# A change to a kernel

A Trainium2 kernel in Tile. Each change is traced through the code before it is run; then its result is given, and at the end why.

## The reference

~~~python
import math
import jax, jax.numpy as jnp
from jax import lax
import numpy as np
D_MODEL = 1024
BATCH = 1
SEQ = 512
DEPTH = 2
N_MIXERS = 2
N_HEADS = 16
HEAD_DIM = D_MODEL // N_HEADS
Q_BLOCK = 128
SSM_GROUP = 16
N_GROUPS = D_MODEL // SSM_GROUP
STATE = 64
D_FF = ((8 * D_MODEL // 3 + 127) // 128) * 128
CONV_W = 3
N_ATTN = (DEPTH + 1) // 2
N_SSM = DEPTH // 2
EPS = 1e-6
DT_MIN = 1e-3
DT_MAX = 1e-1
kernel_name = "hybrid_stickbreak_s5_convffn_adaln"
def rms_norm(x, g):
    xf = x.astype(jnp.float32)
    y = xf * lax.rsqrt(jnp.mean(xf * xf, axis=-1, keepdims=True) + EPS)
    return (y * g.astype(jnp.float32)).astype(x.dtype)
def modulate(h, shift, scale):
    return h * (1 + scale[:, None, :]) + shift[:, None, :]
def stick_breaking_attention(h, w_qkv, w_o):
    b, s, d = h.shape
    q, k, v = jnp.split(h @ w_qkv, 3, axis=-1)
    to_heads = lambda t: t.reshape(b, s, N_HEADS, HEAD_DIM).transpose(0, 2, 1, 3)
    q, k, v = to_heads(q), to_heads(k), to_heads(v)
    kf = k.astype(jnp.float32)
    vf = v.astype(jnp.float32)
    n_blk = s // Q_BLOCK
    qb = q.reshape(b, N_HEADS, n_blk, Q_BLOCK, HEAD_DIM).transpose(2, 0, 1, 3, 4)
    key_pos = jnp.arange(s)
    scale = HEAD_DIM ** -0.5
    def block(args):
        q_blk, blk_idx = args
        q_pos = blk_idx * Q_BLOCK + jnp.arange(Q_BLOCK)
        z = jnp.einsum('bhqd,bhkd->bhqk', q_blk.astype(jnp.float32), kf) * scale
        mask = key_pos[None, :] < q_pos[:, None]
        log_beta = jax.nn.log_sigmoid(z)
        log_1mb = jnp.where(mask, jax.nn.log_sigmoid(-z), 0.0)
        suffix = lax.cumsum(log_1mb, axis=3, reverse=True) - log_1mb
        w = jnp.where(mask, jnp.exp(log_beta + suffix), 0.0)
        o = jnp.einsum('bhqk,bhkd->bhqd', w, vf)
        return o.astype(h.dtype)
    o = lax.map(block, (qb, jnp.arange(n_blk)))
    o = o.transpose(1, 0, 3, 2, 4).reshape(b, s, d)
    return o @ w_o
def s5_ssm(h, w_in, a_re, a_im, log_dt, b_re, b_im, c_re, c_im, d_skip, w_glu, b_glu, w_o):
    b, s, d = h.shape
    u = h @ w_in
    uf = u.astype(jnp.float32)
    ug = uf.reshape(b, s, N_GROUPS, SSM_GROUP)
    lam = lax.complex(a_re.astype(jnp.float32), a_im.astype(jnp.float32))
    dt = jnp.exp(log_dt.astype(jnp.float32))[:, None]
    lam_bar = jnp.exp(lam * dt)
    b_mat = lax.complex(b_re.astype(jnp.float32), b_im.astype(jnp.float32))
    b_bar = ((lam_bar - 1) / lam)[..., None] * b_mat
    bu = jnp.einsum('gph,bsgh->bsgp', b_bar, ug.astype(jnp.complex64))
    a_seq = jnp.broadcast_to(lam_bar, (1, s, N_GROUPS, STATE))
    def combine(e1, e2):
        a1, x1 = e1
        a2, x2 = e2
        return a2 * a1, a2 * x1 + x2
    _, states = lax.associative_scan(combine, (a_seq, bu), axis=1)
    c_mat = lax.complex(c_re.astype(jnp.float32), c_im.astype(jnp.float32))
    y = jnp.einsum('ghp,bsgp->bsgh', c_mat, states).real.reshape(b, s, d)
    y = (y + d_skip.astype(jnp.float32) * uf).astype(h.dtype)
    z = jax.nn.gelu(y)
    g = z * jax.nn.sigmoid(z @ w_glu + b_glu)
    return g @ w_o
def conv_ffn(h, w_up, conv_w, conv_b, w_down):
    up = h @ w_up
    up = lax.conv_general_dilated(
        up, conv_w[:, None, :], window_strides=(1,), padding=[(CONV_W - 1, 0)],
        dimension_numbers=('NWC', 'WIO', 'NWC'), feature_group_count=2 * D_FF) + conv_b
    gate, val = jnp.split(up, 2, axis=-1)
    return (jax.nn.silu(gate) * val) @ w_down
def setup_inputs(seed: int = 0) -> dict:
    key = jax.random.key(seed)
    ks = iter(jax.random.split(key, 40))
    nrm = lambda shape, std: jax.random.normal(next(ks), shape, jnp.float32) * std
    D, G, P, H, F = D_MODEL, N_GROUPS, STATE, SSM_GROUP, D_FF
    n_idx = jnp.arange(P, dtype=jnp.float32)
    inp = {}
    inp["x"] = nrm((BATCH, SEQ, D), 1.0)
    inp["c"] = nrm((BATCH, D), 1.0)
    inp["norm_mix"] = 1.0 + nrm((DEPTH, D), 0.02)
    inp["norm_ffn"] = 1.0 + nrm((DEPTH, D), 0.02)
    inp["w_mod"] = nrm((DEPTH, D, 6 * D), 0.5 * D ** -0.5)
    inp["b_mod"] = nrm((DEPTH, 6 * D), 0.02)
    inp["w_qkv"] = nrm((N_ATTN, D, 3 * D), D ** -0.5)
    inp["w_o_attn"] = nrm((N_ATTN, D, D), D ** -0.5)
    inp["w_in_ssm"] = nrm((N_SSM, D, D), D ** -0.5)
    inp["a_re"] = -0.5 + nrm((N_SSM, G, P), 0.01)
    inp["a_im"] = math.pi * n_idx + nrm((N_SSM, G, P), 0.01)
    inp["log_dt"] = jax.random.uniform(next(ks), (N_SSM, G), jnp.float32,
                                       math.log(DT_MIN), math.log(DT_MAX))
    inp["b_re"] = nrm((N_SSM, G, P, H), (2 * H) ** -0.5)
    inp["b_im"] = nrm((N_SSM, G, P, H), (2 * H) ** -0.5)
    inp["c_re"] = nrm((N_SSM, G, H, P), (2 * P) ** -0.5 * 4.0)
    inp["c_im"] = nrm((N_SSM, G, H, P), (2 * P) ** -0.5 * 4.0)
    inp["d_skip"] = nrm((N_SSM, D), 1.0)
    inp["w_glu"] = nrm((N_SSM, D, D), D ** -0.5)
    inp["b_glu"] = nrm((N_SSM, D), 0.02)
    inp["w_o_ssm"] = nrm((N_SSM, D, D), D ** -0.5)
    inp["w_up"] = nrm((DEPTH, D, 2 * F), D ** -0.5)
    inp["conv_w"] = nrm((DEPTH, CONV_W, 2 * F), CONV_W ** -0.5)
    inp["conv_b"] = nrm((DEPTH, 2 * F), 0.02)
    inp["w_down"] = nrm((DEPTH, F, D), F ** -0.5)
    inp["norm_out"] = 1.0 + nrm((D,), 0.02)
    inp["w_fin"] = nrm((D, 2 * D), 0.5 * D ** -0.5)
    inp["b_fin"] = nrm((2 * D,), 0.02)
    return inp
def reference(x, c, norm_mix, norm_ffn, w_mod, b_mod, w_qkv, w_o_attn, w_in_ssm,
              a_re, a_im, log_dt, b_re, b_im, c_re, c_im, d_skip, w_glu, b_glu, w_o_ssm,
              w_up, conv_w, conv_b, w_down, norm_out, w_fin, b_fin):
    c_act = jax.nn.silu(c)
    for i in range(DEPTH):
        mod = c_act @ w_mod[i] + b_mod[i]
        sh1, sc1, g1, sh2, sc2, g2 = jnp.split(mod, 6, axis=-1)
        h = modulate(rms_norm(x, norm_mix[i]), sh1, sc1)
        j = i // N_MIXERS
        if i % N_MIXERS == 0:
            y = stick_breaking_attention(h, w_qkv[j], w_o_attn[j])
        else:
            y = s5_ssm(h, w_in_ssm[j], a_re[j], a_im[j], log_dt[j], b_re[j], b_im[j],
                       c_re[j], c_im[j], d_skip[j], w_glu[j], b_glu[j], w_o_ssm[j])
        x = x + g1[:, None, :] * y
        h = modulate(rms_norm(x, norm_ffn[i]), sh2, sc2)
        x = x + g2[:, None, :] * conv_ffn(h, w_up[i], conv_w[i], conv_b[i], w_down[i])
    fin = c_act @ w_fin + b_fin
    sh, sc = jnp.split(fin, 2, axis=-1)
    return modulate(rms_norm(x, norm_out), sh, sc)
_drawn_inputs = setup_inputs
def setup_inputs(seed=0):
    import zlib
    import numpy as np
    out = dict(_drawn_inputs(seed))
    spreads = {}
    factors = {'norm_mix': 8.0,
     'norm_ffn': 7.087,
     'a_re': 64.0,
     'b_im': 2.688,
     'c_im': 2.677,
     'b_glu': 64.0,
     'conv_b': 7.45,
     'norm_out': 8.333,
     'b_re': 2.978,
     'c_re': 2.949,
     'b_fin': 2.902}
    for name, (base, spread) in spreads.items():
        noise = np.random.default_rng([zlib.crc32(name.encode()), seed]).standard_normal(out[name].shape)
        drawn = base * np.exp(spread * noise) if base else spread * noise
        out[name] = __import__('jax').numpy.asarray(drawn.astype(out[name].dtype))
    for name, factor in factors.items():
        out[name] = (out[name] * factor).astype(out[name].dtype)
    return out
~~~

## The kernel

This version passes the check below. Parts that the changes do not touch are left out, as marked.

~~~python
import math
from contextlib import ExitStack
import concourse.bass as bass
import concourse.tile as tile
from concourse import mybir
F32 = mybir.dt.float32
F32R = mybir.dt.float32r
BF16 = mybir.dt.bfloat16
I32 = mybir.dt.int32
AF = mybir.ActivationFunctionType
ALU = mybir.AluOpType
PSUM = bass.MemoryType.PSUM
DRAM = bass.MemoryType.DRAM
P = 128
T = 512
D = 1024
KD = D // P
F = 2816
NF = F // P
NH = 16
HD = 64
NG = 64
NPAIR = NG // 2
CH = 8
NC = T // CH
EPS = 1e-6
# ... lines 27 to 37 left out
def trunk(tc, I, out, tap=lambda *a: None):
    with ExitStack() as ctx:
        _trunk(ctx, tc, I, out, tap)
def _trunk(ctx, tc, I, out, tap):
    nc = tc.nc
    V, S, G, PE, SP = nc.vector, nc.scalar, nc.gpsimd, nc.tensor, nc.sync
    def pool(name, bufs=1, **kw):
# ... lines 45 to 49 left out
    np_ = pool("np")
    mm = pool("mm", 6, space=PSUM)
    aux = pool("aux", 2, space=PSUM)
    dram = pool("dram", space=DRAM)
    def bank(p=None, name="ps"):
        p = p or mm
        return p.tile([P, 512], F32, tag="b", name=name)
    x = [xp.tile([P, T], F32, tag=f"x{k}", name=f"x{k}") for k in range(KD)]
    small = cp.tile([P, NSMALL], F32, tag="small", name="small")
    consts = cp.tile([P, 272], F32, tag="consts", name="consts")
    gctx = ExitStack()
# ... lines 61 to 71 stand in the diff
    ones = cp.tile([P, P], F32, tag="ones", name="ones")
    V.memset(ones, 1.0)
    epst = cp.tile([P, 1], F32, tag="epst", name="epst")
    V.memset(epst, EPS)
    identb = cp.tile([P, P], BF16, tag="identb", name="identb")
    maskb = cp.tile([P, P], BF16, tag="maskb", name="maskb")
    V.tensor_copy(identb, ident)
    V.tensor_copy(maskb, maskf)
    S.activation(cact, cact, AF.Silu)
# ... lines 81 to 83 left out
    def load_w(src, n=D, l_eng=None, name="w"):
        raw = wp.tile([P, D], F32, tag="wraw", bufs=3, name=name + "_r")
        wh = wp.tile([P, D], F32R, tag="wH", bufs=NW, name=name + "_h")
        wl = wp.tile([P, D], F32R, tag="wL", bufs=NW, name=name + "_l")
        SP.dma_start(raw[:, :n], src)
        S.activation(wh[:, :n], raw[:, :n], AF.Copy)
        (l_eng or V).tensor_tensor(wl[:, :n], raw[:, :n], wh[:, :n].bitcast(F32), ALU.subtract)
        return wh, wl
    def mm3(ps, lhs, rhs, start, stop):
        (ah, al), (bh, bl) = lhs, rhs
        PE.matmul(ps, ah, bh, start=start, stop=False)
        PE.matmul(ps, ah, bl, start=False, stop=False)
        PE.matmul(ps, al, bh, start=False, stop=stop)
    def wk(w, k):
        return w[0][:, k * P:(k + 1) * P], w[1][:, k * P:(k + 1) * P]
# ... lines 99 to 108 stand in the diff
    def mcol(l, v, j):
        return l * 48 + v * 8 + j
    bgq = []
    for l, v in [(0, 2), (0, 3), (0, 4), (0, 5)] + [(1, v) for v in range(6)] + [(2, 0), (2, 1)]:
        for j in range(KD):
            bgq.append((mcol(l, v, j), None))
        bgq.append((None, mcol(l, v, 0)))
    def bg(n):
        while n > 0 and bgq:
            c, f = bgq.pop(0)
            if c is None:
                gemv_fin(f)
            else:
                gemv_step(c)
                n -= 1
        if bgq and bgq[0][0] is None:
            gemv_fin(bgq.pop(0)[1])
    def scale_of(name, l, base):
        a = cp.tile([P, KD], F32, tag=f"A{name}{l}", name=f"A{name}{l}")
        V.scalar_tensor_tensor(a, mod[:, base:base + KD], 1.0, sm(name, l * KD), ALU.add, ALU.mult)
        return a
    HALF = (slice(0, T // 2), slice(T // 2, T))
    FULL = slice(0, T)
    def new_acc():
        return np_.tile([P, T], F32, tag="acc", bufs=1, name="acc")
    def acc_sq(acc, k, cr=FULL):
# ... lines 135 to 203 stand in the diff
            w = load_w(wsrc(mt), n=n, name=f"{nm}{mt}")
            ps = bank(name=f"{nm}{mt}")
            run(ps, w, FULL)
# ... lines 207 to 220 stand in the diff
            fp = fc.enter_context(tc.tile_pool(name=f"ffn{l}", bufs=1, reuse_waits="tile"))
            def up_w(i, s):
                r = (l * 2 * NF + 2 * i + s) * P
                return load_w(I["w_up"][r:r + P, :], name=f"up{l}_{i}_{s}"), bank(name=f"up{l}_{i}_{s}")
            def conv(i, s, ps):
                mt = s * NF + i
                ca = fp.tile([P, T], F32, tag=f"ca{s}", bufs=2, name=f"ca{s}")
                cw = _OFF["conv_w"] + l * 3 * 2 * NF + mt
                cb = _OFF["conv_b"] + l * 2 * NF + mt
# ... lines 230 to 234 left out
            def glu(i, j, cg, cv):
# ... lines 236 to 240 left out
                S.activation(gh, m, AF.Copy)
                V.tensor_tensor(gl, m, gh.bitcast(F32), ALU.subtract)
                return gh, gl
            i0 = 0
            step = None
            for gi, gn in enumerate((8, 8, 6)):
                gs = []
                i = i0
                if gi == 0:
# ... lines 250 to 256 stand in the diff
                        gs.append(glu(q, q, *(conv(q, s, hd[2 * q + s][3]) for s in range(2))))
                    i = 2
                    step = prep(fc) if prep else (lambda: None)
                for i in range(i, i0 + gn):
                    av = []
                    for s in range(2):
                        w, ps = up_w(i, s)
                        for k in range(KD):
                            mm3(ps, wk(w, k), (h[0][k], h[1][k]), k == 0, k == KD - 1)
                        av.append(conv(i, s, ps))
                    gs.append(glu(i, i - i0, *av))
                    bg(3)
                    step()
# ... lines 270 to 297 stand in the diff
                    mm3(vb[i], (h[0][k][:, tt * P:(tt + 1) * P], h[1][k][:, tt * P:(tt + 1) * P]),
                        (w[0][:, nb * 512:(nb + 1) * 512], w[1][:, nb * 512:(nb + 1) * 512]), k == 0, k == KD - 1)
            vn = ap.tile([P, 4, D], F32, tag="vn", name="vn")
            for i in range(8):
                nb, tt = divmod(i, 4)
                dst = vn[:, tt, nb * 512:(nb + 1) * 512]
                if i % 2:
                    V.tensor_copy(dst, vb[i])
                else:
                    S.activation(dst, vb[i], AF.Copy)
            tap("vn", vn)
            scale = HD ** -0.5
            oT = [None] * 8
# ... lines 311 to 317 stand in the diff
                    t = ap.tile([P, T], F32, tag=nm, bufs=2, name=f"{nm}T{pr}")
                    if s:
                        V.tensor_copy(t, ps)
                    else:
                        S.activation(t, ps, AF.Copy)
                    r.append(t)
                return r
            def att(pr, qT, kT):
                w = [[None] * 4 for _ in range(2)]
                for i in range(4):
                    n = (i + 1) * P
                    zs = []
                    for h2 in range(2):
                        r = slice(h2 * HD, (h2 + 1) * HD)
                        z = bank(aux, f"z{pr}_{i}_{h2}")
                        PE.matmul(z[:, :n], qT[r, i * P:(i + 1) * P], kT[r, :n], start=True, stop=False)
                        zs.append(z)
# ... lines 335 to 342 stand in the diff
                        V.tensor_tensor_scan(om[:, :n][:, ::-1], om[:, :n][:, ::-1], om[:, :n][:, ::-1], 1.0, ALU.mult, ALU.bypass)
                        G.tensor_tensor(be[:, :n], be[:, :n], om[:, 1:n + 1], ALU.mult)
                        w[h2][i] = be
                wT = [[None] * 3 for _ in range(2)]
                for gi, js in enumerate(((0,), (1,), (2, 3))):
                    for h2 in range(2):
                        pt = bank(name=f"t{pr}_{h2}_{gi}")
# ... lines 350 to 361 left out
                for j in range(4):
                    for h2 in range(2):
                        src = wT[h2][min(j, 2)]
                        src = src[:, 256:384] if j == 3 else src[:, :T - j * P]
                        hd = (2 * pr + h2) * HD
                        PE.matmul(po[h2 * HD:(h2 + 1) * HD, j * P:], vn[:, j, hd:hd + HD], src, start=j == 0, stop=j == 3)
                o = ap.tile([P, T], F32, tag=f"o{pr}", name=f"oT{pr}")
                S.activation(o, po, AF.Copy)
                tap(f"o{pr}", o)
                oT[pr] = o
            qk = proj(0)
            for pr in range(8):
# ... lines 374 to 390 stand in the diff
        E = G
        def v32(tag, n=NPAIR, dt=F32, bufs=1):
            return pp.tile([P, n], dt, tag=tag, bufs=bufs, name=tag)
        def expo(dst, src, tg):
            xx, k, r, p = (v32(f"e{q}") for q in range(4))
            ki = v32("eki", dt=I32)
            MAGIC = 12582912.0
            V.tensor_scalar(xx, src, -87.0, 88.0, ALU.max, ALU.min)
            V.tensor_scalar(k, xx, 1.4426950408889634, MAGIC, ALU.mult, ALU.add)
# ... lines 400 to 409 left out
        def gen():
# ... lines 411 to 432 left out
            def cmul(orr, oi, ar, ai, br, bi, t1, t2, e=E):
                e.tensor_tensor(t1, ar, br, ALU.mult)
                e.tensor_tensor(t2, ai, bi, ALU.mult)
                e.tensor_tensor(orr, t1, t2, ALU.subtract)
                e.tensor_tensor(t1, ar, bi, ALU.mult)
                e.tensor_tensor(t2, ai, br, ALU.mult)
                e.tensor_tensor(oi, t1, t2, ALU.add)
            pw = pp.tile([P, 2, 9, NPAIR], F32, tag="pw", name="pw")
# ... lines 441 to 448 left out
            def sq(d, sr, si_):
# ... lines 450 to 475 left out
            pt_ = tc1.enter_context(tc.tile_pool(name="prept", bufs=1, reuse_waits="tile"))
            HP = NPAIR // 2
            for hb in range(2):
                ps_ = slice(hb * HP, (hb + 1) * HP)
                tb = pt_.tile([P, 2, HP, NC], F32, tag="tb", name="tb")
                tt = pt_.tile([P, 2, HP, 32], F32, tag="tt", name="tt")
# ... lines 482 to 494 left out
                E.tensor_scalar(ns, tb[:, 1], -1.0, 0.0, ALU.mult, ALU.add)
                put(2, ns)
                rho = pt_.tile([P, HP, NC], F32, tag="rho", name="rho")
                E.memset(rho[:, :, 0:1], 0.0)
                E.tensor_copy(rho[:, :, 1:], mag[:, ps_].rearrange("p (q o) -> p q o", o=1).to_broadcast([P, HP, NC - 1]))
                put(3, rho)
                yield
# ... lines 502 to 509 stand in the diff
                for q, nm in enumerate(("b_re", "b_im", "c_re", "c_im")):
                    SP.dma_start(bc[:, q, :, :].rearrange("p a b -> p (a b)"), I[nm][:, bi * 64:(bi + 1) * 64])
                def br(ap, n):
                    return ap.rearrange("p (q o) -> p q o", o=1).to_broadcast([P, 4, n])
                bb = pb.tile([P, 2, 4, 16], F32, tag="bb", bufs=2, name="bb")
                t1 = pb.tile([P, 4 * 144], F32, tag="t1", name="t1")
                t2 = pb.tile([P, 4 * 144], F32, tag="t2", name="t2")
# ... lines 517 to 535 stand in the diff
                    return v.rearrange("p q (a o) -> p q a o", o=1).to_broadcast([P, 4, 9, 16])
                def cv(ri):
                    return bc[:, 2 + ri].rearrange("p q (o h) -> p q o h", o=1).to_broadcast([P, 4, 9, 16])
                E.tensor_tensor(v4(t1, 9), cv(0), cpv(0), ALU.mult)
                E.tensor_tensor(v4(t2, 9), cv(1), cpv(1), ALU.mult)
                E.tensor_tensor(cl[:, 0], v4(t1, 9), v4(t2, 9), ALU.subtract)
                E.tensor_tensor(v4(t1, 9), cv(0), cpv(1), ALU.mult)
                E.tensor_tensor(v4(t2, 9), cv(1), cpv(0), ALU.mult)
                E.tensor_tensor(v4(t1, 9), v4(t1, 9), v4(t2, 9), ALU.add)
                E.tensor_scalar(cl[:, 1], v4(t1, 9), -1.0, 0.0, ALU.mult, ALU.add)
                SP.dma_start(sC[bi].rearrange("p r n -> p (r n)"), cl.rearrange("p r q a h -> p (r q a h)"))
                yield
                bt = pb.tile([P, 2, 512], F32, tag="bt", name="bt")
# ... lines 549 to 555 stand in the diff
                bd = pb.tile([P, 2, 4, 32], F32, tag="bd", name="bd")
                E.memset(bd, 0.0)
                for g2 in range(2):
                    rr = slice(g2 * 64, g2 * 64 + 64)
                    E.tensor_copy(bd[rr, :, :, g2 * 16:g2 * 16 + 16], bb[rr])
                pk = bank(aux, f"pk{bi}")
# ... lines 562 to 597 stand in the diff
                    d["B"] = sp.tile([P, 2, 512], F32, tag="pB", bufs=2, name="pB")
                    d["R"] = sp.tile([P, 4, 256], F32, tag="pR", bufs=2, name="pR")
                    d["T"] = sp.tile([P, 8, P], F32, tag="pT", bufs=2, name="pT")
# ... lines 601 to 617 stand in the diff
                    for q in range(4):
                        for ri in range(2):
                            for g2 in range(2):
                                PE.matmul(pv[g2 * 64:g2 * 64 + 64, ri * 256 + q * 64:ri * 256 + q * 64 + 64],
                                          d["B"][:, ri, q * P + g2 * 64:q * P + g2 * 64 + 64], u[:, 2 * q + g2, :], start=True, stop=True)
                    R = d["R"]
                    v2 = pv.rearrange("p (r n) -> p r n", r=2)
                    cosb = R[:, 0:1, :].to_broadcast([P, 2, 256])
                    def tmp(tag):
                        return sp.tile([P, 2, 256], F32, tag=tag, name=tag)
# ... lines 628 to 641 left out
                def st_out(bi):
# ... lines 643 to 645 left out
                    for q in range(4):
                        for g2 in range(2):
                            rr = slice(g2 * 64, g2 * 64 + 64)
                            PE.matmul(py[rr, q * P:(q + 1) * P], u[:, 2 * q + g2, :], d["T"][:, 2 * q + g2, :], start=q == 0, stop=False)
                    for ri in range(2):
                        for q in range(4):
                            for g2 in range(2):
                                rr = slice(g2 * 64, g2 * 64 + 64)
                                PE.matmul(py[rr, q * P:(q + 1) * P], st[rr, ri, q, :], d["C"][rr, ri, q, 16:144], start=False, stop=ri == 1 and q == 3)
                    yn = d["yn"] = sp.tile([P, 8, 4, 16], F32, tag="yn", bufs=2, name="yn")
                    S.activation(yn.rearrange("p i q h -> p q i h"), py.rearrange("p (q i h) -> p q i h", q=4, i=8), AF.Copy)
                def st_tr(bi):
                    yn = blk[bi]["yn"]
                    pz = bank(aux, f"pz{bi}")
# ... lines 660 to 678 stand in the diff
                    if 0 <= s_ - 1 < 8:
                        st_out(s_ - 1)
                    if s_ + 1 < 8:
                        st_load(s_ + 1)
                    if 0 <= s_ - 2 < 8:
# ... lines 684 to 697 stand in the diff
                def zsplit(k):
                    S.activation(zh[0][k], zf[k], AF.Copy)
                    V.tensor_tensor(zh[1][k], zf[k], zh[0][k].bitcast(F32), ALU.subtract)
                def glu_k(k):
                    for mt in range(4):
                        mm3(gb[mt], wk(gw[mt], k), (zh[0][k], zh[1][k]), k == 0, k == KD - 1)
# ... lines 704 to 713 left out
            gz = []
            for mt in range(KD):
                if mt < 4:
                    ps = gb[mt]
                else:
                    w = load_w(I["w_glu"][mt * P:(mt + 1) * P, :], name=f"wgl{mt}")
                    ps = bank(name=f"glu{mt}")
                    for k in range(KD):
                        mm3(ps, wk(w, k), (zh[0][k], zh[1][k]), k == 0, k == KD - 1)
                sg = gp.tile([P, T], F32, tag="sg", bufs=2, name="sgl")
                S.activation(sg, ps, AF.Sigmoid, bias=sm("b_glu", mt, 1))
                V.tensor_tensor(sg, sg, zf[mt], ALU.mult)
                gh = gp.tile([P, T], F32R, tag=f"gzH{mt}", name=f"gzH{mt}")
                gl = gp.tile([P, T], F32R, tag=f"gzL{mt}", name=f"gzL{mt}")
                S.activation(gh, sg, AF.Copy)
# ... lines 729 to 761 stand in the diff
    def pack(w):
        k, m = w.shape
        return w.reshape(k // P, P, m // P, P).transpose(2, 1, 0, 3).reshape(m, k)
    def vec(v):
        return v.reshape(-1, P).T
    def pairs(v):
        return v.reshape(NPAIR, 2 * 64).T
    def pairs16(v):
        return v.reshape(NPAIR, P, 16).transpose(1, 0, 2).reshape(P, NPAIR * 16)
    i = {k: np.asarray(v) for k, v in i.items()}
    g = np.arange(D).reshape(8, 4, 2, 16)
    perm = g.transpose(0, 2, 1, 3).reshape(D)
# ... lines 774 to 815 left out
def kernel(**inputs):
    import numpy as np
    import concourse.bacc as bacc
    from concourse.bass_utils import run_bass_kernel_spmd
    arrays = {f"in_{k}_dram": v for k, v in _layout(inputs).items()}
    nc = bacc.Bacc("TRN2", target_bir_lowering=False, num_devices=1)
# ... lines 822 to 828 stand in the diff
    return np.ascontiguousarray(o.T).reshape(1, T, D)
~~~

## The check

Each version is built for the chip and then run in the instruction-level simulator with its race detector on. The run must end, and the outputs must be finite and agree with the reference within bounds. A version can fail by a data race, a semaphore race, a deadlock, NaN or inf, wrong values, a read of memory that it has not written, or a refusal by the build. The simulator fills memory that was never written with NaN and refuses most reads of bytes that still belong to an earlier tile. Tile gives a tile its slot at its first write; tiles of one tag take their slots in the order in which the code first writes them, while other ready work may be reordered; a deadlock over slots is found when the kernel is built.

## Change 1, to the kernel above

~~~diff
--- before.py
+++ after.py
@@ -61,11 +61,11 @@
     gvp = gctx.enter_context(tc.tile_pool(name="gemv", bufs=1, side="right"))
     cact = gvp.tile([P, D], F32, tag="cact", name="cact")
     junk = gvp.tile([P, D], BF16, tag="junk", name="junk")
+    SP.dma_start(cact, I["c"].to_broadcast([P, D]))
     for k in range(KD):
         SP.dma_start(x[k], I["xT"][k * P:(k + 1) * P, :])
-    SP.dma_start(cact, I["c"].to_broadcast([P, D]))
+    SP.dma_start(consts, I["consts"])
     SP.dma_start(small, I["small"])
-    SP.dma_start(consts, I["consts"])
     ident = consts[:, 0:128]
     maskf = consts[:, 128:256]
     delta = consts[:, 256:272]
@@ -99,10 +99,12 @@
     raw = cp.tile([P, 112], F32, tag="modraw", name="modraw")
     mod = cp.tile([P, 112], F32, tag="mod", name="mod")
     G.memset(raw, 0.0)
-    def gemv_step(col):
+    def gemv_step(col, pinned=True):
         w = gvp.tile([P, D], F32, tag="wg", bufs=2, name=f"wg{col}")
         SP.dma_start(w, I["w_modT"][col * P:(col + 1) * P, :])
-        V.scalar_tensor_tensor(junk, w, 1.0, cact, ALU.mult, ALU.mult, accum_out=raw[:, col:col + 1])
+        ins = V.scalar_tensor_tensor(junk, w, 1.0, cact, ALU.mult, ALU.mult, accum_out=raw[:, col:col + 1])
+        if pinned:
+            tc.keep_in_program_order(ins)
     def gemv_fin(col, n=KD):
         b = sm("b_mod", col, n) if col < 96 else sm("b_fin", col - 96, n)
         V.tensor_tensor(mod[:, col:col + n], raw[:, col:col + n], b, ALU.add)
@@ -135,69 +137,62 @@
         if k == 0:
             S.activation(acc[:, cr], x[0][:, cr], AF.Square)
         else:
-            sq = np_.tile([P, T], F32, tag="sq", bufs=1, name="sq")
+            sq = np_.tile([P, T], F32, tag="sq", bufs=2, name="sq")
             S.activation(sq[:, cr], x[k][:, cr], AF.Square)
             V.tensor_tensor(acc[:, cr], acc[:, cr], sq[:, cr], ALU.add)
-    def rstd_bcast(acc, ranges):
-        ps = bank(aux, "stat")
-        psb = bank(aux, "rbc")
-        dg = np_.tile([P, T], F32, tag="dg", bufs=1, name="dg")
-        for cr in ranges:
-            t0, t1 = cr.start // P, cr.stop // P
-            for i in range(t0, t1):
-                PE.matmul(ps[:, i:i + 1], acc[:, i * P:(i + 1) * P], ones[:, 0:1], start=True, stop=True)
-            v, sd, y, t = (np_.tile([P, 4], F32, tag=g, bufs=2, name=g)[:, :t1 - t0] for g in ("nv", "nsd", "ny", "ntm"))
-            S.activation(sd, ps[:, t0:t1], AF.Sqrt, bias=epst, scale=1.0 / D)
-            V.tensor_scalar(v, ps[:, t0:t1], 1.0 / D, EPS, ALU.mult, ALU.add)
-            V.reciprocal(y, sd)
-            V.tensor_tensor(t, y, y, ALU.mult)
-            V.scalar_tensor_tensor(t, v, -0.5, t, ALU.mult, ALU.mult)
-            V.scalar_tensor_tensor(y, t, 1.5, y, ALU.add, ALU.mult)
-            for i in range(t0, t1):
-                V.tensor_scalar(dg[:, i * P:(i + 1) * P], ident, y[:, i - t0:i - t0 + 1], None, ALU.mult)
-            PE.matmul(psb[:, cr], ones, dg[:, cr], start=True, stop=True)
-        return psb
+    def rstd_new(acc):
+        return dict(acc=acc, ps=bank(aux, "stat"), dg=np_.tile([P, T], F32, tag="dg", bufs=1, name="dg"), bc={})
+    def rstd_part(R, cr, pl):
+        t0, t1 = cr.start // P, cr.stop // P
+        ps, dg = R["ps"], R["dg"]
+        for i in range(t0, t1):
+            PE.matmul(ps[:, i:i + 1], R["acc"][:, i * P:(i + 1) * P], ones[:, 0:1], start=True, stop=True)
+        v, sd, y, t = (np_.tile([P, 4], F32, tag=g, bufs=2, name=g)[:, :t1 - t0] for g in ("nv", "nsd", "ny", "ntm"))
+        S.activation(sd, ps[:, t0:t1], AF.Sqrt, bias=epst, scale=1.0 / D)
+        V.tensor_scalar(v, ps[:, t0:t1], 1.0 / D, EPS, ALU.mult, ALU.add)
+        V.reciprocal(y, sd)
+        V.tensor_tensor(t, y, y, ALU.mult)
+        V.scalar_tensor_tensor(t, v, -0.5, t, ALU.mult, ALU.mult)
+        V.scalar_tensor_tensor(y, t, 1.5, y, ALU.add, ALU.mult)
+        for i in range(t0, t1):
+            V.tensor_scalar(dg[:, i * P:(i + 1) * P], ident, y[:, i - t0:i - t0 + 1], None, ALU.mult)
+        bc = bank(pl, "rbc")
+        PE.matmul(bc[:, cr], ones, dg[:, cr], start=True, stop=True)
+        R["bc"][cr.start] = bc
     def new_h():
         hh = [hp_.tile([P, T], F32R, tag=f"hH{k}", name=f"hH{k}") for k in range(KD)]
         hl = [hp_.tile([P, T], F32R, tag=f"hL{k}", name=f"hL{k}") for k in range(KD)]
         return hh, hl
-    def norm_tile(h, k, psb, a, b, cr=FULL, perm=False):
+    pin = {}
+    def norm_tile(h, k, bc, a, b, cr=FULL, perm=False):
         n = cr.stop - cr.start
         t = np_.tile([P, T], F32, tag="nt1", bufs=2, name="nt1")[:, :n]
         u = np_.tile([P, T], F32, tag="nt2", bufs=1, name="nt2")[:, :n]
-        V.tensor_tensor(t, x[k][:, cr], psb[:, cr], ALU.mult)
-        hh, hl = h[0][k], h[1][k]
-        src, hf = t, hh.bitcast(F32)
+        V.tensor_tensor(t, x[k][:, cr], bc[:, cr], ALU.mult)
+        hh, hl = h[0][k][:, cr], h[1][k][:, cr]
+        hf = hh.bitcast(F32)
+        src = t
         if perm:
-            cc = slice(cr.start // CH, cr.stop // CH)
-            hh, hl, hf = (q.rearrange("p (j c) -> p j c", j=CH)[:, :, cc] for q in (hh, hl, hf))
-            src, u = t.rearrange("p (c j) -> p j c", j=CH), u.rearrange("p (j c) -> p j c", j=CH)
-        else:
-            hh, hl, hf = hh[:, cr], hl[:, cr], hf[:, cr]
+            hh, hl, hf, u = (q.rearrange("p (j c) -> p j c", j=CH) for q in (hh, hl, hf, u))
+            src = t.rearrange("p (c j) -> p j c", j=CH)
         S.activation(hh, src, AF.Identity, bias=b[:, k:k + 1], scale=a[:, k:k + 1])
-        G.tensor_scalar(u, src, a[:, k:k + 1], b[:, k:k + 1], ALU.mult, ALU.add)
+        pin["pool"] = G.tensor_scalar(u, src, a[:, k:k + 1], b[:, k:k + 1], ALU.mult, ALU.add)
         V.tensor_tensor(hl, u, hf, ALU.subtract)
     def resid(mt, ps, gate, cr, acc2, perm):
-        xs, pv = x[mt][:, cr], ps[:, cr]
-        if perm:
-            xs = xs.rearrange("p (c j) -> p j c", j=CH)
-            pv = pv.rearrange("p (j c) -> p j c", j=CH)
-        V.scalar_tensor_tensor(xs, pv, gate, xs, ALU.mult, ALU.add)
+        for c in ((cr,) if cr != FULL or not perm else HALF):
+            xs, pv = x[mt][:, c], ps[:, c]
+            if perm:
+                xs = xs.rearrange("p (c j) -> p j c", j=CH)
+                pv = pv.rearrange("p (j c) -> p j c", j=CH)
+            V.scalar_tensor_tensor(xs, pv, gate, xs, ALU.mult, ALU.add)
         if acc2 is not None:
             acc_sq(acc2, mt, cr)
-    def out_proj(wsrc, rhs, gcol, acc2, nm, tail=2, perm=False, n=D, after=lambda: None):
+    def out_proj(wsrc, rhs, gcol, acc2, nm, tail=3, perm=False, n=D, after=lambda: None):
         nk = len(rhs)
         whole = KD - (tail if acc2 is not None else 0)
-        def sl(ap, cr):
-            if not perm or cr == FULL:
-                return ap[:, cr]
-            return ap.rearrange("p (j c) -> p j c", j=CH)[:, :, cr.start // CH:cr.stop // CH]
         def run(ps, w, cr):
-            o = ps[:, cr]
-            if perm and cr != FULL:
-                o = o.rearrange("p (j c) -> p j c", j=CH)
             for k in range(nk):
-                mm3(o, wk(w, k), (sl(rhs[k][0], cr), sl(rhs[k][1], cr)), k == 0, k == nk - 1)
+                mm3(ps[:, cr], wk(w, k), (rhs[k][0][:, cr], rhs[k][1][:, cr]), k == 0, k == nk - 1)
         def gate(mt):
             return mod[:, gcol + mt:gcol + mt + 1]
         for mt in range(whole):
@@ -207,14 +202,18 @@
             resid(mt, ps, gate(mt), FULL, acc2, perm)
             after()
         ws = [(mt, load_w(wsrc(mt), n=n, name=f"{nm}{mt}"), bank(name=f"{nm}{mt}")) for mt in range(whole, KD)]
+        if acc2 is None:
+            return None
+        R = rstd_new(acc2)
         for cr in HALF:
             for mt, w, ps in ws:
                 run(ps, w, cr)
                 resid(mt, ps, gate(mt), cr, acc2, perm)
-    def ffn(l, acc, prep=None):
+            rstd_part(R, cr, mm if cr.start else aux)
+        return R
+    def ffn(l, R, prep=None):
         b = mod[:, mcol(l, 3, 0):mcol(l, 3, 0) + KD]
         a = scale_of("norm_ffn", l, mcol(l, 4, 0))
-        psb = rstd_bcast(acc, HALF)
         h = new_h()
         acc2 = new_acc()
         with ExitStack() as fc:
@@ -250,7 +249,7 @@
                     hd = [(q, s) + up_w(q, s) for q in range(2) for s in range(2)]
                     for cr in HALF:
                         for k in range(KD):
-                            norm_tile(h, k, psb, a, b, cr)
+                            norm_tile(h, k, R["bc"][cr.start], a, b, cr)
                             for _, _, w, ps in hd:
                                 mm3(ps[:, cr], wk(w, k), (h[0][k][:, cr], h[1][k][:, cr]), k == 0, k == KD - 1)
                     for q in range(2):
@@ -270,28 +269,30 @@
                 def after():
                     bg(1)
                     step()
-                out_proj(lambda mt: I["w_down"][(l * KD + mt) * P:(l * KD + mt + 1) * P, i0 * P:(i0 + gn) * P], gs, mcol(l, 5, 0),
+                R2 = out_proj(lambda mt: I["w_down"][(l * KD + mt) * P:(l * KD + mt + 1) * P, i0 * P:(i0 + gn) * P], gs, mcol(l, 5, 0),
                          acc2 if gi == 2 else None, f"dn{l}_{gi}_", tail=3, n=gn * P, after=after)
                 i0 += gn
             while step():
                 pass
-        return acc2
+        return R2
     def attention(acc):
         with ExitStack() as ac:
             ap = ac.enter_context(tc.tile_pool(name="attn", bufs=1, reuse_waits="tile"))
-            psb = rstd_bcast(acc, (FULL,))
-            rb = np_.tile([P, T], F32, tag="sq", bufs=1, name="rb")
+            R = rstd_new(acc)
+            rstd_part(R, FULL, aux)
+            psb = R["bc"][0]
+            rb = np_.tile([P, T], F32, tag="sq", bufs=2, name="rb")
             S.activation(rb, psb, AF.Copy)
             h = new_h()
             a = cp.tile([P, KD], F32, tag="Amix0", name="Amix0")
             vb = [bank(mm if i < 6 else aux, f"v{i}") for i in range(8)]
             for k in range(KD):
-                gemv_step(mcol(0, 1, k))
-                gemv_step(mcol(0, 0, k))
+                gemv_step(mcol(0, 1, k), False)
+                gemv_step(mcol(0, 0, k), False)
                 gemv_fin(mcol(0, 1, k), 1)
                 gemv_fin(mcol(0, 0, k), 1)
                 V.scalar_tensor_tensor(a[:, k:k + 1], mod[:, mcol(0, 1, k):mcol(0, 1, k) + 1], 1.0, sm("norm_mix", k, 1), ALU.add, ALU.mult)
-                norm_tile(h, k, rb, a, mod[:, 0:KD])
+                norm_tile(h, k, rb if k else psb, a, mod[:, 0:KD])
                 w = load_w(I["w_v"][k * P:(k + 1) * P, :], name=f"wv{k}", l_eng=G)
                 for i in range(8):
                     nb, tt = divmod(i, 4)
@@ -311,7 +312,7 @@
             def proj(pr):
                 r = []
                 for s, nm in enumerate("qk"):
-                    w = load_w(I["w_qk"][(2 * pr + s) * P:(2 * pr + s + 1) * P, :], name=f"w{nm}{pr}")
+                    w = load_w(I["w_qk"][(2 * pr + s) * P:(2 * pr + s + 1) * P, :], name=f"w{nm}{pr}", l_eng=G if s else V)
                     ps = bank(name=f"{nm}{pr}")
                     for k in range(KD):
                         mm3(ps, wk(w, k), (h[0][k], h[1][k]), k == 0, k == KD - 1)
@@ -335,8 +336,8 @@
                     for h2 in range(2):
                         PE.matmul(zs[h2][:, i * P:n], identb, maskb, start=False, stop=True)
                     for h2 in range(2):
-                        be = ap.tile([P, T], F32, tag="be", bufs=6, name="be")
-                        om = ap.tile([P, T + 1], F32, tag="om", bufs=2, name="om")
+                        be = ap.tile([P, T], F32, tag="be", bufs=8, name="be")
+                        om = ap.tile([P, T + 1], F32, tag="om", bufs=4, name="om")
                         S.activation(be[:, :n], zs[h2][:, :n], AF.Sigmoid, scale=scale)
                         S.activation(om[:, :n], zs[h2][:, :n], AF.Sigmoid, scale=-scale)
                         G.memset(om[:, n:n + 1], 1.0)
@@ -374,17 +375,17 @@
                 nxt = proj(pr + 1) if pr < 7 else None
                 att(pr, *qk)
                 qk = nxt
-                bg(4)
+                bg(3)
             oh, ol = new_h()
             for k in range(KD):
                 S.activation(oh[k], oT[k], AF.Copy)
                 V.tensor_tensor(ol[k], oT[k], oh[k].bitcast(F32), ALU.subtract)
             acc2 = new_acc()
-            out_proj(lambda mt: I["w_oa"][mt * P:(mt + 1) * P, :], list(zip(oh, ol)), mcol(0, 2, 0), acc2, "wo")
-        return acc2
+            R = out_proj(lambda mt: I["w_oa"][mt * P:(mt + 1) * P, :], list(zip(oh, ol)), mcol(0, 2, 0), acc2, "wo")
+        return R
     sB = dram.tile([8, P, 2, 512], F32, tag="sB", name="sB")
     sC = dram.tile([8, P, 2, 4 * 144], F32, tag="sC", name="sC")
-    sT = dram.tile([8, 2, 8, 16, 4, P], F32, tag="sT", name="sT")
+    sT = dram.tile([8, P, 8, P], F32, tag="sT", name="sT")
     sR = dram.tile([8, P, 4, 256], F32, tag="sR", name="sR")
     def ssm_prep(fc):
         pp = fc.enter_context(tc.tile_pool(name="prep", bufs=1, reuse_waits="tile"))
@@ -502,8 +503,12 @@
             tc1.close()
             tc2 = ExitStack()
             pb = tc2.enter_context(tc.tile_pool(name="prepb", bufs=1, reuse_waits="tile"))
-            kza = pb.tile([P, 8, 112 + P], F32, tag="kz", name="kz")
+            kza = pb.tile([P, 2, 112 + P], F32, tag="kz", name="kz")
             E.memset(kza[:, :, :112], 0.0)
+            pwb = pp.tile([P, 2, NPAIR, 8], F32, tag="pwb", name="pwb")
+            for ri in range(2):
+                for j in range(8):
+                    E.tensor_copy(pwb[:, ri, :, (j % 4) * 2 + j // 4], pw[:, ri, 7 - j, :])
             for bi in range(8):
                 qs = slice(bi * 4, bi * 4 + 4)
                 bc = pb.tile([P, 4, 4, 16], F32, tag="bc", bufs=1, name="bc")
@@ -517,19 +522,15 @@
                 def v3(t, n):
                     return t[:, :4 * n].rearrange("p (q o) -> p q o", q=4)
                 cmul(bb[:, 0], bb[:, 1], bc[:, 0], bc[:, 1], br(fr[:, qs], 16), br(fi[:, qs], 16), v3(t1, 16), v3(t2, 16))
-                bl = pb.tile([P, 2, 4, 2, 16, 4], F32, tag="bl", name="bl")
+                bl = pb.tile([P, 2, 4, 8, 16], F32, tag="bl", name="bl")
                 cl = pb.tile([P, 2, 4, 9, 16], F32, tag="cl", name="cl")
                 def v4(t, a):
                     return t[:, :4 * a * 16].rearrange("p (q a h) -> p q a h", q=4, a=a)
-                def v5(t):
-                    return t[:, :256].rearrange("p (q h a) -> p q h a", q=4, a=4)
-                for jp in range(2):
-                    def pv(ri):
-                        v = pw[:, ri, :, qs].rearrange("p a q -> p q a")[:, :, (1 - jp):8 - jp:2][:, :, ::-1]
-                        return v.rearrange("p q (o a) -> p q o a", o=1).to_broadcast([P, 4, 16, 4])
-                    def bv(ri):
-                        return bb[:, ri].rearrange("p q (h o) -> p q h o", o=1).to_broadcast([P, 4, 16, 4])
-                    cmul(bl[:, 0, :, jp], bl[:, 1, :, jp], bv(0), bv(1), pv(0), pv(1), v5(t1), v5(t2))
+                def pv(ri):
+                    return pwb[:, ri, qs, :].rearrange("p q (a o) -> p q a o", o=1).to_broadcast([P, 4, 8, 16])
+                def bv(ri):
+                    return bb[:, ri].rearrange("p q (o h) -> p q o h", o=1).to_broadcast([P, 4, 8, 16])
+                cmul(bl[:, 0], bl[:, 1], bv(0), bv(1), pv(0), pv(1), v4(t1, 8), v4(t2, 8))
                 yield
                 def cpv(ri):
                     v = pw[:, ri, :, qs].rearrange("p a q -> p q a")
@@ -549,7 +550,7 @@
                 for ri in range(2):
                     pt = bank(aux, f"pt{bi}_{ri}")
                     for q in range(4):
-                        PE.transpose(pt[:, q * P:(q + 1) * P], bl[:, ri, q].rearrange("p a h b -> p (a h b)"), ident)
+                        PE.transpose(pt[:, q * P:(q + 1) * P], bl[:, ri, q].rearrange("p a h -> p (a h)"), ident)
                     S.activation(bt[:, ri, :], pt, AF.Copy)
                 SP.dma_start(sB[bi].rearrange("p r n -> p (r n)"), bt.rearrange("p r n -> p (r n)"))
                 yield
@@ -562,36 +563,34 @@
                 for ri in range(2):
                     for q in range(4):
                         PE.matmul(pk[q * 32:(q + 1) * 32, :P], bd[:, ri, q, :], cl[:, ri, q, 0:8, :].rearrange("p a h -> p (a h)"), start=ri == 0, stop=ri == 1)
-                kz = kza[:, bi, :]
+                kz = kza[:, bi % 2, :]
                 S.activation(kz[:, 112:], pk[:, :P], AF.Copy)
                 V.scalar_tensor_tensor(kz[:, 112:128], delta, sm("d_skip", bi, 1), kz[:, 112:128], ALU.mult, ALU.add)
+                for j in range(8):
+                    r0 = ((j % 4) * 2 + j // 4) * 16
+                    SP.dma_start(sT[bi, r0:r0 + 16, :, :].rearrange("h g c -> g h c"), kz[:, 112 - 16 * j:240 - 16 * j])
                 yield
-            for j in range(8):
-                SP.dma_start(sT[:, j % 2, :, :, j // 2, :].rearrange("b g h c -> (g h) b c"), kza[:, :, 112 - 16 * j:240 - 16 * j])
             tc2.close()
         g = gen()
         def step():
             try:
-                next(g)
+                with tc.issue_after(pin["pool"].ins):
+                    next(g)
                 return True
             except StopIteration:
                 return False
         return step
-    def ssm(acc):
+    def ssm(R):
         b = mod[:, mcol(1, 0, 0):mcol(1, 0, 0) + KD]
         a = scale_of("norm_mix", 1, mcol(1, 1, 0))
-        psb = rstd_bcast(acc, HALF)
         h = new_h()
-        for cr in HALF:
-            for k in range(KD):
-                norm_tile(h, k, psb, a, b, cr, perm=True)
         with ExitStack() as zc:
             zp = zc.enter_context(tc.tile_pool(name="ssz", bufs=1, reuse_waits="tile"))
             zf = [zp.tile([P, T], F32, tag=f"z{k}", name=f"z{k}") for k in range(KD)]
             gl_w = []
             with ExitStack() as sc:
                 sp = sc.enter_context(tc.tile_pool(name="ssm", bufs=1, reuse_waits="tile"))
-                ua = sp.tile([P, NG, 16, 4], F32, tag="ua", name="ua")
+                ua = sp.tile([P, 2, NG, 2, 16], F32, tag="ua", name="ua")
                 blk = [dict() for _ in range(8)]
                 def st_load(bi):
                     d = blk[bi]
@@ -601,17 +600,17 @@
                     d["C"] = sp.tile([P, 2, 4, 144], F32, tag="pC", bufs=2, name="pC")
                     SP.dma_start(d["B"].rearrange("p r n -> p (r n)"), sB[bi].rearrange("p r n -> p (r n)"))
                     SP.dma_start(d["R"].rearrange("p r n -> p (r n)"), sR[bi].rearrange("p r n -> p (r n)"))
-                    for jp in range(2):
-                        SP.dma_start(d["T"][jp * 64:jp * 64 + 64], sT[bi, jp].rearrange("g h a c -> (h a) g c"))
+                    SP.dma_start(d["T"].rearrange("p r n -> p (r n)"), sT[bi].rearrange("p r n -> p (r n)"))
                     SP.dma_start(d["C"].rearrange("p r q n -> p (r q n)"), sC[bi].rearrange("p r n -> p (r n)"))
                 def st_in(bi):
                     d = blk[bi]
                     pu = bank(aux, f"pu{bi}")
                     for gi in range(8):
-                        for jp in range(2):
-                            rr = slice(jp * 64, jp * 64 + 64)
-                            g = bi * 8 + gi
-                            PE.matmul(pu[rr, gi * 64:gi * 64 + 64], ua[rr, g].rearrange("p a h -> p (a h)"), ident[rr, jp * 64:jp * 64 + 64], start=True, stop=True)
+                        for hf in range(2):
+                            for jl in range(4):
+                                rr = slice(jl * 32, jl * 32 + 32)
+                                PE.matmul(pu[rr, gi * 64 + hf * 32:gi * 64 + hf * 32 + 32], ua[rr, hf, bi * 8 + gi].rearrange("p a h -> p (a h)"),
+                                          ident[rr, jl * 32:jl * 32 + 32], start=True, stop=True)
                     u = d["u"] = sp.tile([P, 8, NC], F32, tag="u", bufs=2, name="u")
                     S.activation(u.rearrange("p g c -> p (g c)"), pu, AF.Copy)
                     pv = bank(name=f"pv{bi}")
@@ -660,19 +659,19 @@
                     for i in range(8):
                         for g2 in range(2):
                             rr = slice(g2 * 64, g2 * 64 + 64)
-                            PE.matmul(pz[rr, i * 64:i * 64 + 64], yn[rr, i].rearrange("p q h -> p (q h)"), ident[rr, g2 * 64:g2 * 64 + 64], start=True, stop=True)
+                            PE.matmul(pz.rearrange("p (f i c) -> p i f c", f=2, i=8)[rr, i], yn[rr, i].rearrange("p q h -> p (q h)"), ident[rr, g2 * 64:g2 * 64 + 64], start=True, stop=True)
                     S.activation(zf[bi], pz, AF.Gelu_apprx_tanh)
                     tap(f"z{bi}", zf[bi])
-                def u_chunk(nb, kp, ub):
-                    w = load_w(I["w_in"][(nb * 4 + kp) * P:(nb * 4 + kp + 1) * P, :], name=f"win{nb}_{kp}")
-                    for k2 in range(2):
-                        k = kp * 2 + k2
-                        wr = (w[0][:, k2 * 512:(k2 + 1) * 512], w[1][:, k2 * 512:(k2 + 1) * 512])
-                        for tt in range(4):
-                            mm3(ub[tt], (h[0][k][:, tt * P:(tt + 1) * P], h[1][k][:, tt * P:(tt + 1) * P]), wr, k == 0, k == KD - 1)
-                def u_evac(nb, ub):
-                    for tt in range(4):
-                        S.activation(ua[:, nb * 32:(nb + 1) * 32, :, tt], ub[tt].rearrange("p (g h) -> p g h", h=16), AF.Copy)
+                def u_w(nb, kp):
+                    return load_w(I["w_in"][(nb * 4 + kp) * P:(nb * 4 + kp + 1) * P, :], name=f"win{nb}_{kp}")
+                def u_mm(w, k, ub, tts):
+                    k2 = k % 2
+                    wr = (w[0][:, k2 * 512:(k2 + 1) * 512], w[1][:, k2 * 512:(k2 + 1) * 512])
+                    for tt in tts:
+                        mm3(ub[tt], (h[0][k][:, tt * P:(tt + 1) * P], h[1][k][:, tt * P:(tt + 1) * P]), wr, k == 0, k == KD - 1)
+                def u_evac(nb, ub, tts):
+                    for tt in tts:
+                        S.activation(ua[:, tt // 2, nb * 32:(nb + 1) * 32, tt % 2, :], ub[tt].rearrange("p (g h) -> p g h", h=16), AF.Copy)
                 def stage(s_):
                     if s_ < 8:
                         st_in(s_)
@@ -684,14 +683,20 @@
                         st_tr(s_ - 2)
                 st_load(0)
                 ub = [bank(name=f"u0_{tt}") for tt in range(4)]
-                for kp in range(4):
-                    u_chunk(0, kp, ub)
-                u_evac(0, ub)
+                ws = [u_w(0, kp) for kp in range(4)]
+                for hf, cr in enumerate(HALF):
+                    tts = (2 * hf, 2 * hf + 1)
+                    for k in range(KD):
+                        norm_tile(h, k, R["bc"][cr.start], a, b, cr, perm=True)
+                        u_mm(ws[k // 2], k, ub, tts)
+                    u_evac(0, ub, tts)
                 ub = [bank(name=f"u1_{tt}") for tt in range(4)]
                 for kp in range(4):
-                    u_chunk(1, kp, ub)
+                    w = u_w(1, kp)
+                    for k in (2 * kp, 2 * kp + 1):
+                        u_mm(w, k, ub, range(4))
                     stage(kp)
-                u_evac(1, ub)
+                u_evac(1, ub, range(4))
                 zh = new_h()
                 gw = [load_w(I["w_glu"][mt * P:(mt + 1) * P, :], name=f"wgl{mt}") for mt in range(4)]
                 gb = [bank(name=f"glu{mt}") for mt in range(4)]
@@ -729,33 +734,35 @@
                 V.tensor_tensor(gl, sg, gh.bitcast(F32), ALU.subtract)
                 gz.append((gh, gl))
             acc2 = new_acc()
-            out_proj(lambda mt: I["w_os"][mt * P:(mt + 1) * P, :], gz, mcol(1, 2, 0), acc2, "wos", perm=True)
-        return acc2
+            R = out_proj(lambda mt: I["w_os"][mt * P:(mt + 1) * P, :], gz, mcol(1, 2, 0), acc2, "wos", perm=True)
+        return R
     acc = new_acc()
     for k in range(KD):
         acc_sq(acc, k)
-    acc = attention(acc)
+    R = attention(acc)
     for k in range(KD):
         tap(f"x1_{k}", x[k])
-    acc = ffn(0, acc, prep=ssm_prep)
+    R = ffn(0, R, prep=ssm_prep)
     for k in range(KD):
         tap(f"x2_{k}", x[k])
     bg(1000)
     gctx.close()
-    acc = ssm(acc)
+    R = ssm(R)
     for k in range(KD):
         tap(f"x3_{k}", x[k])
-    acc = ffn(1, acc)
+    R = ffn(1, R)
     a = scale_of("norm_out", 0, mcol(2, 1, 0))
     b = mod[:, mcol(2, 0, 0):mcol(2, 0, 0) + KD]
-    psb = rstd_bcast(acc, HALF)
     with tc.tile_pool(name="fin", bufs=1, reuse_waits="tile") as op:
         for cr in HALF:
             for k in range(KD):
-                t = op.tile([P, T // 2], F32, tag="t", bufs=3, name="ft")
-                o = op.tile([P, T // 2], F32, tag="o", bufs=4, name="fo")
-                V.tensor_tensor(t, x[k][:, cr], psb[:, cr], ALU.mult)
-                S.activation(o, t, AF.Identity, bias=b[:, k:k + 1], scale=a[:, k:k + 1])
+                t = op.tile([P, T // 2], F32, tag="t", bufs=4, name="ft")
+                o = op.tile([P, T // 2], F32, tag="o", bufs=16, name="fo")
+                V.tensor_tensor(t, x[k][:, cr], R["bc"][cr.start][:, cr], ALU.mult)
+                if k % 2:
+                    G.tensor_scalar(o, t, a[:, k:k + 1], b[:, k:k + 1], ALU.mult, ALU.add)
+                else:
+                    S.activation(o, t, AF.Identity, bias=b[:, k:k + 1], scale=a[:, k:k + 1])
                 SP.dma_start(out[k * P:(k + 1) * P, cr], o)
 def _layout(i):
     import numpy as np
@@ -822,7 +829,7 @@
     aps = {k: nc.dram_tensor(f"in_{k}_dram", arrays[f"in_{k}_dram"].shape, F32, kind="ExternalInput").ap()
            for k in (n[3:-5] for n in arrays)}
     out = nc.dram_tensor("out_0_dram", (D, T), F32, kind="ExternalOutput").ap()
-    with tile.TileContext(nc) as tc:
+    with tile.TileContext(nc, schedule_with_timeline_sim=True) as tc:
         trunk(tc, aps, out)
     r = run_bass_kernel_spmd(nc, [arrays], core_ids=[0])
     o = r.results[0]["out_0_dram"]
~~~

### Trace

1. The hunks in order.
- Input DMAs are reordered: `cact`, `x`, `consts`, `small`.
- `gemv_step` gains `pinned` and calls `tc.keep_in_program_order(ins)`.
- `sq` gets 2 buffers. `rstd_bcast` is split into `rstd_new`/`rstd_part`, with broadcast banks in aux or mm.
- `norm_tile`, `resid` and `out_proj` use a permutation inside each half. The default tail becomes 3, and `out_proj` returns R.
- `ffn` takes R and `attention` returns R; `rb` is in `sq`; the k = 0 norm reads `psb`.
- `proj` moves one subtract to G; `be` 8 buffers, `om` 4; `bg(3)`.
- `sT` is `[8, P, 8, P]`; `kza` shrinks to 2; `pwb` is new; `bl` is reordered; the T DMAs move into the bi loop; `issue_after` is added.
- `ssm`: `ua` layout, 32-row matmuls in `st_in`, strided `pz` output, norms merged with u chunks.
- Final stage: more buffers and G on odd k. The entry point gets `schedule_with_timeline_sim=True`.

2. Column order. With `perm`, `h[:, cr]` has 256 columns viewed `(j c)`, j = 8, c = 32. Column f*256 + j*32 + c' holds token f*256 + c'*8 + j. `src` is `t` viewed `(c j)`, and `u` and `hf` use the same view. `resid` splits FULL into HALF when `perm` is set, with x as `(c j)` and ps as `(j c)` per half. A tail half therefore reads plain `rhs[:, cr]` and updates exactly that half of x. The `acc_sq` that follows reads those same tokens. This is consistent.

3. Does `ua` carry the new order? In `u_mm`, tt selects 128 columns: half tt//2, j from 4*(tt%2) to 4*(tt%2)+3. The PSUM partition is jl*32 + c'. `u_evac` writes `ua[:, tt // 2, g, tt % 2, :]`. `st_in` takes rows jl*32..+31 and M = (a h) = 32, and writes `pu[jl*32 + a*16 + h, gi*64 + hf*32 + c']`. First trip: j = 0 or 4. Last trip: jl = 3, rows 96..127, j = 3 or 7. Row = ((j%4)*2 + j//4)*16 + h, and column = chunk hf*32 + c'. All 64 chunk columns and all 128 rows are written for each gi.

4. Do 32-row tiles collide in bank `pu`? Row tile jl writes only output quadrant jl. The Trainium skill (PSUM page) reports error 1004 for different row tiles in one bank × quadrant; no quadrant here has two row tiles. That page also quotes a vendor sentence forbidding different row tiles in one bank at the same time, so a doubt about the chip stays. The measured collision case does not match these writes. Starts 0/32/64/96 are the legal tile positions. `start=True` clears bits only, and each product is complete in one matmul.

5. B rows. `pwb[..., (j % 4) * 2 + j // 4] = pw[:, ri, 7 - j]`: j = 0 goes to slot 0 with power 7, j = 5 to slot 3 with power 2, j = 7 to slot 7 with power 0. The removed code had jp = 0 giving 7,5,3,1 and jp = 1 giving 6,4,2,0, which is also 7-j. `bl[..., a, h]` transposes to row a*16 + h, matching step 3. All eight slots are written before `cmul` reads them. `v4(t1, 8)` needs 512 elements and `t1` has 576.

6. T rows. `pk` partitions are q*32 + g2*16 + h = g*16 + h. The DMA for j writes `sT[bi, r0:r0+16]` viewed `g h c` from `kz[:, 112-16j:240-16j]`, with r0 as in step 3. j = 0 reads columns 112..239 and j = 7 reads 0..127. Eight values of r0 cover 0..127. Columns 0..111 of both slots are zeroed by `E.memset(kza[:, :, :112], 0.0)` and never overwritten. Block bi+2 rewrites slot bi % 2; Tile makes that write wait for the DMA readers.

7. Is that DMA legal? The destination is 8×16×128 and the source is 128 partitions × 128. Both hold 16384 elements in the same g, h, c order. The source keeps its partitions in dim 0, so the DMA page's warning about later dims stepping partitions does not apply as written. That page picks k from both sides' separate slowest dims, so unequal shapes exist in hardware. Whether the builder insists on equal Python shapes is not printed. This is a residual refusal risk.

8. `pz.rearrange(... "p i f c")[rr, i]` is 64 × 2 × 32 while `ident[rr, ...]` is 64 × 64. Chunk f*32 + c' lands at f*256 + i*32 + c', the order of step 2. i = 0 and 7 give starts 0 and 224 in each half, so all 512 columns are written. Shape strictness is the same open point.

9. Aux slots (2). In a tail, `stat` and the first `rbc` take both; the second `rbc` goes to mm beside 3 `ws` banks, 4 of 6. `ffn` then holds 4 `hd` banks plus one `rbc`, 5 of 6. `ssm` holds 4 `ub` plus one. Could the leftover `while step()` calls in ffn(0) block, since `rbc` stays in aux until `ssm`? `stat` is released after half 1. Nothing in prep needs both slots at once: `pt` is evacuated per ri. No cycle is seen.

10. Attention uses `vb[6]`, `vb[7]` in aux. They first write after `norm_tile` k = 0, the last reader of `psb`; k ≥ 1 reads `rb`. `rb` uses one of two `sq` slots and dies at k = 7. That V read waits on no later matmul, so both slots come free.

11. `bg(3)` over 8 pairs gives 24 steps: vectors (0,2), (0,3), (0,4). The last call leaves the `None` entry in front, and `if bgq and bgq[0][0] is None` finishes it. `scale_of("norm_ffn", 0, ...)` reads (0,4) afterwards, exactly in time. (0,5) needs 8 more steps, and ffn gives 18 before its first `out_proj`. The remaining 64 are covered by later calls and `bg(1000)`.

12. Halves in `rstd_part`: half 1 writes stat columns 2, 3 and dg columns 256..511. `acc` has one buffer, and the next `acc` is first written after both halves are read. Each `bc` half is read only at the `cr` it wrote; attention writes all 512.

13. `pin["pool"]` is set by `norm_tile` before prep starts. The edge runs from an earlier G instruction to later prep G instructions, so it adds no cycle. `keep_in_program_order` and the `.ins` attribute are not documented by the printed lines.

14. Space. Attention grows by 2 × 2048 for `be`, about 2 × 2052 for `om` before padding, and 2048 for `sq`: roughly 10 KiB. `NW` and one `ap` tag are left out, so the total cannot be formed. Final `o` takes 16 × 1 KiB after the large pools have closed. G there reads SBUF only, which is legal.

15. Weighing. Layouts of u, B, T, z and x agree, and banks and gemv timing close. The riskiest new access is the T DMA, closed for content by `r0 = ((j % 4) * 2 + j // 4) * 16`. What remains is builder acceptance of unequal shapes, or space. A pass is the likely result; a refusal would be the first alternative.

Verdict before the run: it passes the check (chance of passing: 75 in 100).

### Result

The version passed the check.

## Why change 1 passed

A near version gave wrong values:

~~~text
output 0 (1, 512, 1024): relative error 1.293e-01 (under 2e-2 is asked for); farthest at (0, 461, 396): -34.095863342285156 for -20.735614776611328
~~~

From that version to this one:

~~~diff
--- before.py
+++ after.py
@@ -660,5 +660,5 @@
                         for g2 in range(2):
                             rr = slice(g2 * 64, g2 * 64 + 64)
-                            PE.matmul(pz[rr, i * 64:i * 64 + 64], yn[rr, i].rearrange("p q h -> p (q h)"), ident[rr, g2 * 64:g2 * 64 + 64], start=True, stop=True)
+                            PE.matmul(pz.rearrange("p (f i c) -> p i f c", f=2, i=8)[rr, i], yn[rr, i].rearrange("p q h -> p (q h)"), ident[rr, g2 * 64:g2 * 64 + 64], start=True, stop=True)
                     S.activation(zf[bi], pz, AF.Gelu_apprx_tanh)
                     tap(f"z{bi}", zf[bi])
~~~

The easiest place to break was the column order of `zf`. `st_tr` writes it and `resid` decodes it; the GLU and output projection between keep columns in place. With `perm`, `resid` now reads each 256-column half as `"p (j c) -> p j c"`, so column f*256 + j*32 + c' must hold token f*256 + c'*8 + j. The line `pz.rearrange("p (f i c) -> p i f c", f=2, i=8)[rr, i]` writes chunk f*32 + c' of position i exactly there.

The near version wrote `pz[rr, i * 64:i * 64 + 64]`, column i*64 + chunk. Token 461 is chunk 57, position 5, so `resid` takes column 256 + 160 + 25 = 441. The old write put i = 6, chunk 57 there, which is token 462. The orders agree only at f = 0, i = 0 and f = 1, i = 7: 64 of 512 columns. Every column was still written, so nothing was NaN or unread. The residual received other tokens' mixer output. That line is the only one that differs between the run with an error of 1.293e-01, whose farthest point is token 461, and the run that passed. The deciding rule is the code's own: writer and reader must share one permutation.

The trace in hindsight. The forecast was right. Steps 2 and 8 decided it: step 2 fixed the order that `resid` decodes, and step 8 placed the `pz` chunks in it. No conclusion of the trace is false, but step 2 is loosely worded: `u` and `hf` are viewed `(j c)`, as `h` is, and only `src` is viewed `(c j)`. The pass settles the open doubts of steps 7 and 8, that the build takes the differently shaped DMA and matmul operands, and of step 14, that space suffices. Step 13 rested on builder calls that no printed line defines, and the build took them. Step 14 could not form its total because `NW` and one `ap` tag are left out. The doubt of step 4, four row tiles writing separate quadrants of one PSUM bank, is not settled for the chip by a simulator pass; not run there.

To carry over. When a change moves a column permutation from the whole row into each half, compute one token's column at every writer and at the final reader, choosing a token where the old and new orders differ.
